# A change to a kernel

A Trainium2 kernel in raw Bass. Each change is traced through the code before it is run; then its result is given, and at the end why.

## The inputs

From the reference program:

~~~python
D_MODEL = 1024
BATCH = 1
SEQ = 512
DEPTH = 1
MLA_HEADS = 8
MLA_NOPE = 64
MLA_ROPE = 32
MLA_QK = MLA_NOPE + MLA_ROPE
MLA_V = 64
Q_LORA = 256
KV_LORA = 128
ROPE_THETA = 10000.0
Q_BLOCK = 128
RWKV_HEADS = 8
RWKV_HEAD = 64
RWKV_WIDTH = RWKV_HEADS * RWKV_HEAD
DECAY_LORA = 64
AAA_LORA = 64
GATE_LORA = 128
RWKV_SLAB = 3 * RWKV_WIDTH + DECAY_LORA + AAA_LORA + GATE_LORA
GN_EPS = 64e-5
IN_SIZES = (Q_LORA, KV_LORA, MLA_ROPE, RWKV_SLAB, D_MODEL, D_MODEL)
D_IN = sum(IN_SIZES)
N_EXPERTS = 32
TOP_K = 4
D_FF = D_MODEL
SWIGLU_LIMIT = 7.0
SWIGLU_ALPHA = 1.702
EXPERT_BLOCK = 128
NORM_EPS = 1e-6
kernel_name = 'hybrid_mla_rwkv7_moe_adaln'
~~~

## The kernel

This version passes the check below. Parts that the changes do not touch are left out, as marked.

~~~python
import math
from contextlib import ExitStack
import concourse.bass as bass
from concourse import mybir
F32 = mybir.dt.float32
F32R = mybir.dt.float32r
BF16 = mybir.dt.bfloat16
I32 = mybir.dt.int32
U32 = mybir.dt.uint32
ALU = mybir.AluOpType
ACT = mybir.ActivationFunctionType
AX_X = mybir.AxisListType.X
P = 128
SEQ, D = 512, 1024
NT, KD = SEQ // P, D // P
HEADS, NOPE, ROPE, DV = 8, 64, 32, 64
QK = NOPE + ROPE
HALF = ROPE // 2
# ... lines 19 to 27 left out
N_EXP, TOP_K, D_FF = 32, 4, 1024
# ... lines 29 to 33 left out
JOBS = 64
# ... lines 35 to 46 left out
        self.sem, self.value, self.count = sem, {n: i + 1 for i, n in enumerate(names)}, 0
# ... lines 48 to 52 left out
    def at(self, name):
        return self.sem, self.value[name]
def names(fmt, n):
    return [fmt.format(i) for i in range(n)]
class Space:
    def __init__(self, nc, ctx, a):
        self.nc, self.ctx, self.a = nc, ctx, a
    def sb(self, ctx, **shapes):
        return [ctx.enter_context(self.nc.sbuf_tensor(f"sb_{name}", shape, dt)) for name, (shape, dt) in shapes.items()]
    def sem(self, ctx, name):
        return ctx.enter_context(self.nc.semaphore(name))
    def steps(self, ctx, name, order):
        return Steps(self.sem(ctx, name), order)
# ... lines 66 to 89 left out
PE_K = 4
LATE = 8
ADA_ORDER = (0, 2, 1, 3)
def phase_adaln(nc, g):
    a = g.a
    with ExitStack() as ctx:
# ... lines 96 to 101 left out
        row_in = [g.sem(ctx, f"ada_row_in{i}") for i in range(4)]
        pool_s = g.steps(ctx, "a_consts", names("c{}", N_CONSTS))
        accs, qs, ks = range(PE_K, KD), range(4), range(KD)
        HALF_K = KD // 2
        vec = g.steps(ctx, "a_vec", ["rows", "cols", "cond"] + names("r{}", PE_K)
                      + [f"a{q}_{k}" for q in (0, 1) for k in accs] + ["mcol0", "gain0"] + [f"a2_{k}" for k in accs] + ["rstd"]
                      + [f"a3_{k}" for k in accs] + ["h0", "h2", "mcol1", "gain1", "h4", "h6"])
# ... lines 109 to 186 left out
        def _(ve):
# ... lines 188 to 199 left out
            def accumulated(q):
# ... lines 201 to 204 left out
                before = g.ada_b_rows[:, q, :]
                for k in accs:
# ... lines 207 to 209 left out
                    before = g.ada_sum[:, q % 2, :]
# ... lines 211 to 297 left out
        for at in (slice(0, 64), slice(64, P)):
# ... lines 299 to 331 left out
def phase_project(nc, g):
    with ExitStack() as ctx:
        tile = ([P, SEQ], F32)
        (g.wa, g.sg, g.not_mu, g.ka, g.rn) = g.sb(ctx, wa=tile, sg=tile, not_mu=([P, NMU], F32), ka=tile, rn=tile)
        quarter = lambda buf, i: buf[:, 2 * i:2 * i + 2, :].rearrange("p a (b n) -> p (a b) n", n=SEQ)
# ... lines 337 to 343 left out
        late_acc, bias_row = g.v[:, 0:2, :], g.v[:, 2:4, :]
        late_in = [g.sem(ctx, f"late_in{i}") for i in range(4)]
        bias_in = [g.sem(ctx, f"late_bias_in{i}") for i in range(2)]
        late_ops = [f"ad{j}{k}" for j in range(LATE) for k in range(KD)]
        late_at, done = {}, 0
# ... lines 349 to 361 left out
        vec = g.steps(ctx, "b_vec", ["not_mu", "no_bias"] + late_at["front"] + [x for n in lerps[:10] for x in [n] + late_at.get(n, [])] + names("kk0{}", 4)
                      + [x for i in f4 for x in forms(i) + ({1: ["v0", "v1"], 2: ["v2", "v3"]}.get(i, []))]
                      + names("bv{}", 4))
# ... lines 365 to 370 left out
        def _(sp):
            def bias(j):
                sp.dma_start(bias_row[0:1, j % 2, :], g.a["ada_b"][:, 512 * (j + 4):512 * (j + 4) + 512]).then_inc(bias_in[j % 2], 16)
            def part(j):
# ... lines 375 to 483 left out
        def _(ve):
# ... lines 485 to 488 left out
            def late(name):
                for n in late_at.get(name, []):
                    j, k = int(n[2]), int(n[3])
                    acc, before = late_acc[:, j % 2, :], bias_row[:, j % 2, :]
# ... lines 493 to 495 left out
                    if k:
                        ve.wait_ge(*vec.at(f"ad{j}{k - 1}"))
                        before = acc
# ... lines 499 to 553 left out
def phase_rwkv(nc, g):
    with ExitStack() as ctx:
        fts, pair = range(FT), range(2)
        UNITS = 2 * NT
# ... lines 558 to 561 left out
        (g.tok, g.square) = g.sb(ctx, tok=([P, 2, NT, 4, P], F32), square=([P, 2, SEQ], F32))
        ysq = g.square
        more_tok = g.ring[:, 2, :].rearrange("p (f t a n) -> p f t a n", f=2, t=NT, a=4)
        def tok(f):
# ... lines 566 to 610 left out
        vec = g.steps(ctx, "c_vec", vec_names)
# ... lines 612 to 748 left out
        def _(po):
            def masked(l, f):
                mask = g.level_mask[:, l:l + 1, :].broadcast_to([P, UNITS, 64])
# ... lines 752 to 801 left out
        def _(ve):
            mask = g.gram_mask[:, :, :].rearrange("p a n -> p (a n)").unsqueeze(1).broadcast_to([P, 4, 128])
# ... lines 804 to 856 left out
def phase_mla(nc, g):
    with ExitStack() as ctx:
        (g.w_q, g.w_kv, g.cT, g.qk, g.sqk, g.rope, g.v_tok, g.probT, g.o_tok, g.ss2, g.ssn, g.stat, g.trig, g.ang, g.turns,
         g.posf, g.junk2, g.tab, g.kr, g.krt, g.small, g.wcol) = g.sb(ctx, w_q=([P, 2, HEADS * QK], F32), w_kv=([P, HEADS * (NOPE + DV)], F32),
# ... lines 861 to 864 left out
             tab=([P, 4, NT, HALF], F32), kr=([P, NT, ROPE], F32), krt=([P, 6, NT, HALF], F32), small=([P, 6, NT], F32), wcol=([P, 2], F32))
# ... lines 866 to 868 left out
        prob = g.qk[:, 0, :, :].rearrange("p h n -> p (h n)").rearrange("p (a n) -> p a n", n=SEQ)
# ... lines 870 to 882 left out
        vec = g.steps(ctx, "d_vec", ["ones", "posf", "ang", "n0", "n1", "n2", "n3"] + [f"r{j}{i}" for j in range(2) for i in range(3)] + ["shift", "cl0", "cl1"]
                      + ["ksq", "kss", "m1", "m2", "vs0", "vs1", "bq", "bk0", "bk1"] + names("tab{}", 4) + names("kc{}", 4) + ["kd0", "kd1", "sv", "kr"]
                      + [x for t in ts for x in [f"{n}{t}" for n in ("red", "c1_", "s2_", "c2_", "s1_", "o1_", "o2_", "rk", "k0_", "k1_", "kr_")]
                         + ([f"tq{t - 1}0", f"tq{t - 1}1", f"fr{t - 1}", f"fs{t - 1}"] if t else []) + [f"rq{t}"]] + ["tq30", "tq31", "fr3", "fs3"]
                      + [x for u in units for x in ([f"ov{u - 3}"] if u >= 3 else []) + [f"mx{u}", f"ng{u}"] + ([f"rs{u - 1}"] if u else []) + ([f"md{late_after[u - 1]}"] if u - 1 in late_after else [])] + [f"rs{len(units) - 1}", f"ov{len(units) - 3}", f"ov{len(units) - 2}", f"ov{len(units) - 1}"])
# ... lines 888 to 900 left out
        last = len(units) - 1
# ... lines 902 to 918 left out
        def _(te):
# ... lines 920 to 923 left out
            def up(t):
# ... lines 925 to 1200 left out
def phase_output(nc, g):
    with ExitStack() as ctx:
# ... lines 1203 to 1206 left out
        ks, ts = range(KD), range(NT)
# ... lines 1208 to 1218 left out
        vec = g.steps(ctx, "e_vec", names("hT{}", 2) + names("ob{}", 4) + ["p0"] + names("ob{}", 8)[4:] + ["p1"]
                      + [x for i in range(4) for x in (f"ga{2 * i}", f"ga{2 * i + 1}", f"p{i + 2}")] + both + names("s{}", 8)[1:] + ["p9"] + evens)
# ... lines 1221 to 1345 left out
        def _(ve):
# ... lines 1347 to 1356 left out
            def gate(x, dst, i):
# ... lines 1358 to 1373 left out
            for i in ks:
# ... lines 1375 to 1377 left out
                ve.wait_ge(*vec.at(f"gb{i}"))
# ... lines 1379 to 1396 left out
class Turns:
    def __init__(self, sem, order):
        self.sem, self.place, self.n, self.done = sem, {s: i + 1 for i, s in enumerate(order)}, len(order), 0
        assert len(self.place) == self.n
    def __call__(self, name):
        self.done += 1
        assert self.place[name] == self.done, (name, self.place[name], self.done)
        return self.sem, 1
    def credit(self):
        return self.sem, self.n
    def at(self, name, turn):
        return self.sem, self.n * turn + (self.n + self.place[name])
    def before(self, name, turn):
        return self.sem, self.n * turn + self.place[name]
G, CAP, STRIP = 3, 96, 32
SLOTS, UP, DOWN = 12, 8, 4
SPARE = SLOTS - UP
BLOCKS = SEQ // CAP + 1
def load_up(g, sp, s, e, k):
    src = g.a["w_gate_up"][0][e, P * k:P * k + P, :]
    sp.dma_start(g.w_raw[:, s, :], src.rearrange("a p n -> p (a n)")).then_inc(g.raw_in[s], 16)
# ... lines 1418 to 1423 stand in the diff
def add_rows(g, po, at, sem):
    po.indirect_dma_start(out=g.out[0], out_offset=bass.IndirectOffsetOnAxis(ap=at, axis=0), in_=g.y[0:CAP, :], in_offset=None,
                          bounds_check=SEQ - 1, oob_is_err=False, compute_op=ALU.add).then_inc(sem, 16)
def phase_route(nc, g):
    with ExitStack() as ctx:
# ... lines 1429 to 1441 stand in the diff
        placed = rows[:, 1536:2048].rearrange("p (t k e) -> p t k e", t=NT, k=TOP_K)
        whole, part = (rows[:, 2048 + 128 * i:2176 + 128 * i].rearrange("p (t e) -> p t e", t=NT) for i in range(2))
        weight = g.weight
        logits = rows[:, 2432:2560].rearrange("p (t e) -> p t e", t=NT)
# ... lines 1446 to 1450 left out
        neg, total, inv = rows[:, 2776:2780], rows[:, 2780:2784], rows[:, 2784:2788]
        ex = rows[:, 2788:2804].rearrange("p (t k) -> p t k", t=NT)
        place, slot_f, job_f = (rows[:, 2804 + 16 * i:2820 + 16 * i] for i in range(3))
        c_row, logitsT = rows[0:1, 2868:2900], rows[:, 3072:3584]
# ... lines 1455 to 1479 stand in the diff
                load_up(g, sp, k, slice(0, 1), k)
# ... lines 1481 to 1486 stand in the diff
            sp.wait_ge(g.h2_out, 16 * NT)
# ... lines 1488 to 1499 stand in the diff
            po.wait_ge(*pool.at("x_slot"))
            po.wait_ge(g.h2_out, 16 * NT)
            po.wait_ge(*vec.at("tok"))
            gather_rows(g, po, g.row_of[0:CAP, 0:1])
            po.tensor_tensor(chosen, choice, wide(g.prob[:, :, :]), ALU.mult).then_inc(*pool("chosen"))
            po.wait_ge(*pool.at("chosen"))
            po.tensor_tensor(weight[:, :, :], chosen[:, :, 0, :], chosen[:, :, 1, :], ALU.add).then_inc(*pool("w1"))
            for name, k, then in (("w1", 2, "w2"), ("w2", 3, "weight")):
                po.wait_ge(*pool.at(name))
                po.tensor_tensor(weight[:, :, :], weight[:, :, :], chosen[:, :, k, :], ALU.add).then_inc(*pool(then))
        @block.scalar
        def _(sc):
            sc.wait_ge(*vec.at("ss"))
            sc.activation(rstd, ss, ACT.Sqrt, bias=g.eps[:, 0:1], scale=1.0 / D).then_inc(*act("std"))
            for k in ks[1::2]:
                sc.wait_ge(*pe.at(f"h{k}"))
                sc.copy(xT[:, k, :], ps[k][:, :]).then_inc(*act(f"h{k}"))
            sc.copy(g.ones_b[:, :], g.ones[:, :]).then_inc(*act("ones_b"))
            sc.copy(g.later_b[:, :], g.later[:, :]).then_inc(*act("later_b"))
# ... lines 1519 to 1530 stand in the diff
                for t in ts:
                    mm = te.transpose(ps[k][:, P * t:P * t + P], g.x[:, t, P * k:P * k + P], g.ident[:, :])
                mm.then_inc(*pe(f"h{k}"))
            def router(k):
                te.wait_ge(*(act if k % 2 else vec).at(f"h{k}"))
                at = slice(N_EXP * (k % 4), N_EXP * (k % 4) + N_EXP)
# ... lines 1537 to 1553 left out
            te.matmul(ps[2][:, 0:N_EXP], g.ones[0:1, :], c_row, start=True, stop=True).then_inc(*pe("cb"))
# ... lines 1555 to 1569 left out
            te.wait_ge(*act.at("later_b"))
# ... lines 1571 to 1578 left out
            te.matmul(ps[5][:, 0:64], g.fourfold[:, :], block_sum[0:N_EXP, 0:64], start=True, stop=True).then_inc(*pe("js"))
            te.matmul(ps[7][:, 0:N_EXP], block_sum[0:N_EXP, :], g.later_b[0:N_EXP, 0:N_EXP], start=True, stop=True).then_inc(*pe("base"))
# ... lines 1581 to 1598 left out
        def _(ve):
# ... lines 1600 to 1629 left out
            then(ve.tensor_reduce(mask_one, choice.rearrange("p t k e -> p t e k"), AX_X, ALU.add), "mask")
            ve.tensor_copy(mask[:, :, :, :], mask_one.unsqueeze(2).broadcast_to([P, NT, 4, N_EXP])).then_inc(*vec("mask2"))
            ve.tensor_copy(g.fourfold[:, :].rearrange("p (a e) -> p a e", a=4), g.later[0:N_EXP, 0:N_EXP].unsqueeze(1).broadcast_to([N_EXP, 4, N_EXP])).then_inc(*vec("later4"))
# ... lines 1633 to 1639 left out
            then(ve.tensor_scalar(part, in_expert, 1.0 / CAP, 0.5 / CAP - 0.5, ALU.mult, ALU.add), "part")
            then(ve.tensor_scalar(whole, part, ROUND, ROUND, ALU.add, ALU.subtract), "whole")
            then(ve.scalar_tensor_tensor(part, whole, float(P - CAP), in_expert, ALU.mult, ALU.add), "spread")
# ... lines 1643 to 1648 left out
            ve.tensor_scalar(g.slot_i[:, :], g.place_i[:, :], P - 1, None, ALU.bitwise_and).then_inc(*vec("slot_i"))
            then(ve.tensor_scalar(g.job_i[:, :], g.place_i[:, :], 7, None, ALU.logical_shift_right), "job_i")
            ve.tensor_copy(slot_f, g.slot_i[:, :]).then_inc(*vec("slot_f"))
            then(ve.tensor_copy(job_f, g.job_i[:, :]), "job_f")
            units = NT * TOP_K
            goal = g.goal[:, :, :].rearrange("p t k -> p (t k)")
            for h in range(2):
                at, n = slice(8 * h, 8 * h + 8), 8
                ve.tensor_tensor(g.in_slot[:, at, 0:CAP], g.iota_row[:, 0:CAP].unsqueeze(1).broadcast_to([P, n, CAP]), slot_f[:, at].unsqueeze(2).broadcast_to([P, n, CAP]),
                                 ALU.is_equal).then_inc(*vec(f"in_slot{h}"))
                then(ve.tensor_tensor(in_job[:, at, :], g.iota_row[:, 0:JOBS].unsqueeze(1).broadcast_to([P, n, JOBS]), job_f[:, at].unsqueeze(2).broadcast_to([P, n, JOBS]),
                                      ALU.is_equal), f"in_job{h}")
                ve.tensor_tensor(g.in_job[:, at, :], in_job[:, at, :], goal[:, at].unsqueeze(2).broadcast_to([P, n, JOBS]), ALU.mult).then_inc(*vec(f"in_tok{h}"))
            ve.wait_ge(*act.at("ex3"))
            then(ve.reciprocal(inv, total), "inv")
            then(ve.tensor_tensor(g.prob[:, :, :], ex, inv.unsqueeze(2).broadcast_to([P, NT, TOP_K]), ALU.mult), "prob")
            share = g.prob[:, :, :].rearrange("p t k -> p (t k)")
            then(ve.tensor_copy(g.prob_hi[:, :], share), "prob_hi")
            ve.tensor_tensor(g.prob_lo[:, :], share, g.prob_hi[:, :].bitcast(F32), ALU.subtract).then_inc(*vec("prob_lo"))
            def shares(a, part):
                return ve.tensor_tensor(g.in_prob[:, :, a, :], in_job, part[:, :].bitcast(F32).unsqueeze(2).broadcast_to([P, units, JOBS]), ALU.mult)
            ve.wait_ge(*vec.at("prob_lo"))
            shares(0, g.prob_hi).then_inc(*vec("in_hi"))
            then(ve.tensor_copy(job_end, ps[5][:, 0:64]), "js")
            jobs = g.iota_row[:, 0:JOBS]
            ve.tensor_tensor(oh_lt, jobs, job_end, ALU.is_ge).then_inc(*vec("jg"))
            ve.wait_ge(*pe.at("tok"))
            then(ve.tensor_scalar(g.row_of[:, :], ps[0][:, 0:JOBS], float(EMPTY), None, ALU.add), "goal")
            ve.tensor_scalar(g.row_of[:, :], g.row_of[:, :], 2, None, ALU.logical_shift_right).then_inc(*vec("tok"))
            ve.wait_ge(*vec.at("prob_lo"))
            shares(1, g.prob_lo).then_inc(*vec("in_lo"))
# ... lines 1680 to 1691 stand in the diff
            ve.tensor_scalar(g.table[0:1, 0:1], ps[5][0:1, 64:65], -1.0, None, ALU.add).then_inc(*vec("nb"))
            then(ve.tensor_copy(g.prob_of[:, :], ps[2][:, 0:JOBS]), "prob0")
            ve.tensor_tensor(g.prob_of[:, :], g.prob_of[:, :], ps[2][:, JOBS:2 * JOBS], ALU.add).then_inc(*vec("prob_of"))
# ... lines 1695 to 1718 stand in the diff
        out_set = g.sem(ctx, "out_set")
        gate = g.mod[:, 3, :]
# ... lines 1721 to 1726 stand in the diff
            return UP + k if k < SPARE else k - SPARE
        def down_slot(q):
            return SPARE + q
        def loaded(s, turn):
            return raw_in[s], 16 * turn + (16 if s >= UP else 32)
        def was_used(s, turn):
            return used[s], (turn if s >= UP else turn + 1)
        def done(s, turn):
            return used[s], turn + 2
        def turned(b, r):
# ... lines 1737 to 1744 stand in the diff
                    load_up(g, sp, up_slot(k), bass.ds(after, 1), k)
                for q in range(DOWN):
                    sp.wait_ge(*was_used(down_slot(q), turn))
                    load_down(g, sp, down_slot(q), bass.ds(e, 1), q, raw_in[down_slot(q)])
            second = sp.value_load(g.table[0:1, 2:3], min_val=0, max_val=N_EXP - 1)
            for k in range(SPARE):
                load_up(g, sp, UP + k, bass.ds(second, 1), k)
            last = last_job(sp)
            rest_of_turn(0, sp.value_load(g.table[0:1, 1:2], min_val=0, max_val=N_EXP - 1), second)
            for i, (t, n) in enumerate(bias_units[NT:]):
# ... lines 1755 to 1766 stand in the diff
            sp.wait_ge(last_stored, 16)
        @block.tensor
        def _(te):
            def features(i):
                for j in range(4):
# ... lines 1772 to 1788 stand in the diff
                    first, last, k = q == 0 and r == 0, q == DOWN - 1 and r == 1, 2 * q + r
                    for j in range(G):
                        for c in range(G):
                            at = slice(STRIP * c, STRIP * c + STRIP)
                            te.matmul(down_bank[j][at, 0:256], g.aT[:, k, at], g.w_raw[:, s, 1024 * r + 256 * j:1024 * r + 256 * j + 256], start=first, stop=last)
# ... lines 1794 to 1796 left out
            def activations_turned(turn, marks):
                te.wait_ge(*vec.before("ac1", turn))
                te.wait_ge(*act.before("xh", turn))
                for b in range(G):
                    if b == 2:
                        te.wait_ge(*vec.before("ac2", turn))
                        te.wait_ge(*vec.before("xl", turn))
# ... lines 1804 to 1807 left out
            def bias_down(group):
                for i, (t, n) in list(enumerate(bias_units))[G * group:G * group + G]:
                    if i >= G:
                        te.wait_ge(*first_vec.at(f"gb{i - G}"))
                    at = slice(N_EXP * t, N_EXP * t + N_EXP)
# ... lines 1813 to 1820 stand in the diff
            te.wait_ge(*first_act.at("xh"))
            te.wait_ge(*first_vec.at("xl"))
            for k in range(UP):
                te.wait_ge(raw_in[k], 16)
                up(k, k).then_inc(used[k], 1)
                if k == 0:
                    for t in ts:
                        mm = te.transpose(turn_bank[0][0:N_EXP, P * t:P * t + P], g.weight[:, t, :], g.ident[:, :])
                    mm.then_inc(*first_pe("wT"))
                    te.wait_ge(*first_act.at("wT"))
                if k in (1, 4, 6):
                    bias_down((k - 1) // 2 if k > 1 else 0)
            te.wait_ge(x_in, 32)
            features(0).then_inc(*first_pe("xt2"))
            features(1).then_inc(*pe.credit())
            te.wait_ge(*first_vec.at("gb5"))
            for _ in range(12):
# ... lines 1838 to 1845 stand in the diff
                te.wait_ge(x_in, 16 * turn + 48)
                te.wait_ge(*act.at("aT", turn))
                te.wait_ge(*vec.at("aT", turn))
                for i in range(2):
                    features(i).then_inc(*pe(f"xt{i}"))
                te.wait_ge(*act.before("y", turn))
                te.wait_ge(*vec.before("y", turn))
                for q in range(DOWN):
                    te.wait_ge(*loaded(down_slot(q), turn))
                    down(down_slot(q), q).then_inc(used[down_slot(q)], 1)
            activations_turned(last, last_pe)
            te.wait_ge(*last_act.at("aT"))
            te.wait_ge(*last_vec.at("aT"))
            te.wait_ge(*act.before("y", last))
            te.wait_ge(*vec.before("y", last))
# ... lines 1861 to 1865 left out
        def _(sc):
            def features_copy():
                for k in range(4):
                    mm = sc.activation(g.xT[:, k, :], turn_bank[0][:, CAP * k:CAP * k + CAP], ACT.Identity, scale=g.mod_cols[:, 1, k:k + 1], bias=g.mod_cols[:, 0, k:k + 1])
                return mm
            def turned_copy():
# ... lines 1872 to 1879 stand in the diff
                    mm = sc.copy(g.y[STRIP * j:STRIP * j + STRIP, 256 * G:D], down_bank[j][CAP:P, 0:256])
                return mm
            last = last_job(sc)
            sc.wait_ge(*first_pe.at("xt0"))
            features_copy().then_inc(*first_act("xh"))
            sc.wait_ge(*first_pe.at("wT"))
# ... lines 1886 to 1902 stand in the diff
                sc.wait_ge(*vec.at("share", turn))
                sc.wait_ge(*done(DOWN_DONE, turn))
                rows().then_inc(*act("y"))
            sc.wait_ge(*last_pe.at("tr0"))
            turned_copy().then_inc(*last_act("aT"))
            sc.wait_ge(*last_vec.at("share"))
            sc.wait_ge(*last_pe.at("d"))
            rows().then_inc(*last_act("y"))
        @block.gpsimd
# ... lines 1912 to 1918 stand in the diff
            gather_rows(g, po, g.row_of[0:CAP, 1:2])
            po.wait_ge(*pe.credit())
# ... lines 1921 to 1928 stand in the diff
                tick(1)
                add_rows(g, po, g.row_now[0:CAP, 0:1], y_out)
            po.wait_ge(*last_vec.at("y"))
# ... lines 1932 to 1939 stand in the diff
                return mm
            def turned_copy():
# ... lines 1942 to 1949 stand in the diff
                halves = lambda x: x[:, b, :].rearrange("p (n r) -> p n r", r=2)
                return ve.scalar_tensor_tensor(out, halves(gated_c), GATED_MAX, halves(up_c), ALU.min, ALU.mult)
            def share(job):
                return ve.tensor_scalar(g.prob_now[:, :], g.prob_of[:, job], 0, None, ALU.add)
            def goal(job):
# ... lines 1955 to 1961 left out
            def turned_rows():
                at = slice(256 * G, D)
                return shared(at, g.y[0:CAP, at])
            def biased(i, t, n):
                at = slice(512 * n, 512 * n + 512)
                ve.tensor_tensor(g.bias_part[:, i % 2, :], down_bank[i % G][:, :], gate[:, at], ALU.mult).then_inc(*first_vec(f"gb{i}"))
# ... lines 1968 to 1985 stand in the diff
                ve.wait_ge(*first_vec.at(f"uc{b}"))
                activated(b).then_inc(*first_vec(f"ac{b}"))
            ve.wait_ge(*pe.credit())
            features_copy().then_inc(*vec.credit())
# ... lines 1990 to 1997 stand in the diff
                    ve.wait_ge(*vec.at(f"uc{b}", turn))
                    activated(b).then_inc(*vec(f"ac{b}"))
                ve.wait_ge(*pe.at("xt1", turn))
                ve.tensor_scalar(g.row[:, :], g.row_of[:, bass.ds(turn + 3, 1)], 0, None, ALU.add).then_inc(*vec("row"))
                features_copy().then_inc(*vec("xl"))
                ve.wait_ge(y_out, 16 * turn + 16)
                share(bass.ds(turn, 1)).then_inc(*vec("share"))
                goal(bass.ds(turn, 1)).then_inc(*vec("goal"))
                ve.wait_ge(*vec.at("share", turn))
                ve.wait_ge(*done(DOWN_DONE, turn))
                wide_rows().then_inc(*vec("yw"))
                ve.wait_ge(*vec.at("yw", turn))
                ve.wait_ge(*act.at("y", turn))
                turned_rows().then_inc(*vec("y"))
            ve.wait_ge(*last_pe.at("tr1"))
            turned_copy().then_inc(*last_vec("aT"))
            ve.wait_ge(y_out, 16 * last + 16)
            share(bass.ds(last, 1)).then_inc(*last_vec("share"))
            goal(bass.ds(last, 1)).then_inc(*last_vec("goal"))
            ve.wait_ge(*last_vec.at("share"))
            ve.wait_ge(*last_pe.at("d"))
            wide_rows().then_inc(*last_vec("yw"))
            ve.wait_ge(*last_vec.at("yw"))
            ve.wait_ge(*last_act.at("y"))
            turned_rows().then_inc(*last_vec("y"))
def decoder_layer(nc, a, out):
    with ExitStack() as ctx:
# ... lines 2025 to 2027 left out
        (g.x, g.mod, g.cols, g.eps, g.ones, g.ident, g.head_ones, g.later, g.iota_row, g.iota_part, g.goal, g.b_router,
         g.w_router, g.w_gain, g.mod_cols, g.squares) = g.sb(ctx, x=([P, NT, D], F32), mod=([P, 4, D], F32), cols=([P, N_ROWS], F32), eps=([P, 2], F32),
             ones=([P, P], F32), ident=([P, P], F32), head_ones=([P, P], F32), later=([P, P], F32),
# ... lines 2031 to 2039 left out
        with ExitStack() as mixer:
# ... lines 2041 to 2051 left out
            phase_project(nc, g)
            phase_rwkv(nc, g)
            rwkv.close()
            (g.oT,) = g.sb(mixer, oT=([P, FT, SEQ], F32))
            phase_mla(nc, g)
# ... lines 2057 to 2069 stand in the diff
            phase_experts(nc, g)
_INS = ["x", "c", "positions", "ada_w", "ada_b", "norm_mix_w", "norm_ffn_w", "w_in",
        "q_a_norm_w", "w_q_up", "kv_a_norm_w", "w_kv_up", "q_norm_w", "k_norm_w", "w_o_mla", "rwkv_mu",
        "rwkv_w0", "rwkv_w2", "rwkv_a0", "rwkv_a2", "rwkv_g2", "rwkv_k_k", "rwkv_k_a", "rwkv_r_k",
        "rwkv_ln_w", "rwkv_ln_b", "rwkv_w_o", "w_out", "w_router", "b_router", "w_gate_up", "b_gate_up",
# ... lines 2075 to 2089 left out
~~~

## The check

Each version is built for the chip and then run in the instruction-level simulator with its race detector on. The run must end, and the outputs must be finite and agree with the reference within bounds. A version can fail by a data race, a semaphore race, a deadlock, NaN or inf, wrong values, a read of memory that it has not written, or a refusal by the build. The simulator fills memory that was never written with NaN and refuses most reads of bytes that still belong to an earlier tile.

## Change 1, to the kernel above

~~~diff
--- before.py
+++ after.py
@@ -1418,6 +1418,8 @@
 def load_down(g, sp, s, e, q, sem):
     src = g.a["w_down"][0][e, 2 * P * q:2 * P * q + 2 * P, :]
     sp.dma_start(g.w_raw[:, s, :], src.rearrange("a (p r) n -> p (a r n)", r=2)).then_inc(sem, 16)
+def load_bias(g, eng, e):
+    eng.dma_start(g.bias_row[0:1, :], g.bias_rows[e, :]).then_inc(g.row_in, 16)
 def gather_rows(g, po, at):
     po.indirect_dma_start(out=g.x_slot[0:CAP, :], out_offset=None, in_=g.h2_rows[:, :], in_offset=bass.IndirectOffsetOnAxis(ap=at, axis=0),
                           bounds_check=SEQ - 1, oob_is_err=False).then_inc(g.x_in, 16)
@@ -1429,13 +1431,15 @@
         area = g.w_raw[:, UP:SLOTS, :].rearrange("p a n -> p (a n)")
         h2 = area[:, 0:NT * D].rearrange("p (t d) -> p t d", t=NT)
         xT = area[:, NT * D:2 * NT * D].rearrange("p (k n) -> p k n", k=KD)
-        (g.bias_raw, g.route_rows, g.top_i, g.slot_i, g.job_i, g.in_slot, g.in_job, g.in_prob, g.prob_hi, g.prob_lo, g.mask, g.ones_b, g.later_b,
-         g.fourfold, g.block_sum) = g.sb(ctx, bias_raw=([P, G, 512], F32), route_rows=([P, NT * D + 256], F32), top_i=([P, NT, 8], U32), slot_i=([P, NT * TOP_K], I32), job_i=([P, NT * TOP_K], I32),
+        (g.route_rows, g.top_i, g.slot_i, g.job_i, g.in_slot, g.in_job, g.in_prob, g.prob_hi, g.prob_lo, g.mask, g.ones_b, g.later_b,
+         g.fourfold, g.block_sum) = g.sb(ctx, route_rows=([P, NT * D + 256], F32), top_i=([P, NT, 8], U32), slot_i=([P, NT * TOP_K], I32), job_i=([P, NT * TOP_K], I32),
              in_slot=([P, NT * TOP_K, P], F32R), in_job=([P, NT * TOP_K, JOBS], F32R), in_prob=([P, NT * TOP_K, 2, JOBS], F32R), prob_hi=([P, NT * TOP_K], F32R), prob_lo=([P, NT * TOP_K], F32R),
              mask=([P, NT, 4, N_EXP], BF16), ones_b=([P, P], BF16), later_b=([P, P], BF16), fourfold=([N_EXP, P], BF16), block_sum=([P, P], BF16))
         rows = g.route_rows[:, :]
         job_end, oh_lt = (rows[:, 64 * i:64 * i + 64] for i in range(2))
         merge = rows[:, 128:160]
+        wide_bias = g.bias[0:N_EXP, :, :].rearrange("p s n -> p (s n)")
+        narrow_bias = g.bias[N_EXP:2 * N_EXP, 0, :]
         mask, block_sum, mask_one = g.mask, g.block_sum, rows[:, 256:384].rearrange("p (t e) -> p t e", t=NT)
         choice = rows[:, 512:1024].rearrange("p (t k e) -> p t k e", t=NT, k=TOP_K)
         chosen = rows[:, 1024:1536].rearrange("p (t k e) -> p t k e", t=NT, k=TOP_K)
@@ -1455,25 +1459,21 @@
         in_job = rows[:, 3072:4096].rearrange("p (u j) -> p u j", j=JOBS)
         ts, ks = range(NT), range(KD)
         pe = g.steps(ctx, "f_pe", names("h{}", KD) + ["c", "cb", "lgT", "lg", "count", "rank", "js", "base", "tok", "prob_of", "table", "total"])
-        act = g.steps(ctx, "f_act", ["std"] + [f"h{k}" for k in ks[1::2]] + ["ones_b", "later_b"] + names("xr{}", NT) + ["bias_even", "bias_hi"] + names("ex{}", NT))
+        act = g.steps(ctx, "f_act", ["std"] + [f"h{k}" for k in ks[1::2]] + ["ones_b", "later_b"] + names("xr{}", NT) + ["bias_up"] + names("ex{}", NT))
         vec = g.steps(ctx, "f_vec", ["ss"] + [f"h{k}" for k in ks[0::2]] + ["rstd", "merge", "c", "lgT", "lg0", "lg"]
                       + names("max{}", NT) + names("mi{}", NT) + ["idx", "neg", "choice", "mask", "mask2", "later4",
                          "b0", "b1", "b2", "b3", "b4", "part", "whole", "spread", "base", "rank", "placed", "place", "place_i", "slot_i", "job_i", "slot_f", "job_f"]
                       + [f"{x}{h}" for h in range(2) for x in ("in_slot", "in_job", "in_tok")]
-                      + ["inv", "prob", "prob_hi", "prob_lo", "in_hi", "js", "jg", "goal", "tok", "in_lo", "je", "lt", "table", "bias_lo00", "bias_lo01", "bias_lo10", "bias_lo11", "tab", "nb", "prob0", "prob_of"])
-        pool = g.steps(ctx, "f_pool", ["pick0", "pick1", "pick2", "no_slot", "x_slot", "chosen", "w1", "w2", "weight"])
+                      + ["inv", "prob", "prob_hi", "prob_lo", "in_hi", "js", "jg", "goal", "tok", "in_lo", "je", "lt", "table", "tab", "nb", "prob0", "prob_of"])
+        pool = g.steps(ctx, "f_pool", ["no_slot", "x_slot", "chosen", "w1", "w2", "weight"])
         bias_in, down_in = g.sem(ctx, "bias_in"), g.sem(ctx, "down_in")
-        pairs = lambda x: x[:, :, :].rearrange("p s (n a) -> p (s n) a", a=2)
         wide = lambda x: x.unsqueeze(3).broadcast_to([P, NT, TOP_K, N_EXP])
         block = ctx.enter_context(nc.Block())
         ps = g.ps
         @block.sync
         def _(sp):
-            for i in range(2):
-                sp.dma_start(g.bias_raw[N_EXP * i:N_EXP * i + N_EXP, :, :], g.a["b_gate_up"][0][:, 0:512 * G].rearrange("e (s n) -> e s n", s=G)).then_inc(bias_in, 16)
-                at = slice(64 + N_EXP * i, 64 + N_EXP * i + N_EXP)
-                for j in range(G):
-                    sp.dma_start(g.bias_raw[at, j, :], g.a["b_gate_up"][0][:, 512 * G:]).then_inc(bias_in, 16)
+            sp.dma_start(wide_bias, g.a["b_gate_up"][0][:, 0:512 * G]).then_inc(bias_in, 16)
+            sp.dma_start(narrow_bias, g.a["b_gate_up"][0][:, 512 * G:]).then_inc(bias_in, 16)
             for t in ts:
                 sp.dma_start(g.b_down[N_EXP * t:N_EXP * t + N_EXP, :], g.a["b_down"][0]).then_inc(down_in, 16)
             for k in ks[:4]:
@@ -1481,6 +1481,9 @@
             for t in ts:
                 sp.wait_ge(*act.at(f"xr{t}"))
                 sp.dma_start(g.h2_rows[P * t:P * t + P, :], h2[:, t, :]).then_inc(g.h2_out, 16)
+            sp.wait_ge(*act.at("bias_up"))
+            sp.dma_start(g.bias_rows[:, 0:512 * G], wide_bias).then_inc(g.bias_out, 16)
+            sp.dma_start(g.bias_rows[:, 512 * G:], narrow_bias).then_inc(g.bias_out, 16)
             for k in ks[4:]:
                 load_up(g, sp, k, slice(0, 1), k)
             sp.wait_ge(down_in, 16 * NT)
@@ -1488,12 +1491,6 @@
             sp.wait_ge(*pe.at("lgT"))
         @block.gpsimd
         def _(po):
-            po.memset(g.pick[:, :], 0.0).then_inc(*pool("pick0"))
-            po.wait_ge(*pool.at("pick0"))
-            po.memset(g.pick[0:64, 0:CAP], 1.0).then_inc(*pool("pick1"))
-            po.wait_ge(*pool.at("pick1"))
-            po.memset(g.pick[64:P, CAP:P], 1.0).then_inc(*pool("pick2"))
-            po.wait_ge(*pool.at("pick2"))
             po.memset(g.in_slot[:, :, CAP:P].bitcast(F32), 0.0).then_inc(*pool("no_slot"))
             po.wait_ge(*pool.at("no_slot"))
             po.memset(g.x_slot[:, :], 0.0).then_inc(*pool("x_slot"))
@@ -1519,12 +1516,16 @@
             sc.wait_ge(*vec.at("rstd"))
             for t in ts:
                 sc.activation(h2[:, t, :], g.x[:, t, :], ACT.Copy, scale=rstd[:, t:t + 1]).then_inc(*act(f"xr{t}"))
-            sc.wait_ge(bias_in, 16 * (2 + 2 * G))
-            sc.copy(pairs(g.bias)[:, :, 0], pairs(g.bias_raw)[:, :, 0]).then_inc(*act("bias_even"))
-            sc.activation(pairs(g.bias)[:, :, 1], pairs(g.bias_raw)[:, :, 1], ACT.Identity, bias=g.ones[:, 0:1]).then_inc(*act("bias_hi"))
+            sc.wait_ge(bias_in, 16 * 2)
+            for part in (wide_bias, narrow_bias):
+                up = part.rearrange("p (n a) -> p n a", a=2)[:, :, 1]
+                mm = sc.activation(up, up, ACT.Identity, bias=g.ones[0:N_EXP, 0:1])
+            mm.then_inc(*act("bias_up"))
             sc.wait_ge(*vec.at("neg"))
             for t in ts:
                 sc.activation(ex[:, t, :], top[:, t, 0:TOP_K], ACT.Exp, bias=neg[:, t:t + 1], accum_out=total[:, t:t + 1]).then_inc(*act(f"ex{t}"))
+            sc.wait_ge(g.bias_out, 16 * 2)
+            load_bias(g, sc, slice(0, 1))
         @block.tensor
         def _(te):
             def features(k):
@@ -1680,12 +1681,6 @@
             then(ve.tensor_tensor(job_end, job_end, block_sum[:, 0:64], ALU.add), "je")
             then(ve.tensor_tensor(job_end, jobs, job_end, ALU.is_lt), "lt")
             ve.tensor_tensor(g.job_of[:, :], oh_lt, job_end, ALU.mult).then_inc(*vec("table"))
-            ve.wait_ge(*act.at("bias_hi"))
-            for i in range(2):
-                at = slice(64 * i + N_EXP, 64 * i + 2 * N_EXP)
-                raw, hi = pairs(g.bias_raw)[at], pairs(g.bias)[at]
-                ve.tensor_tensor(hi[:, :, 0], raw[:, :, 0], hi[:, :, 0].bitcast(F32), ALU.subtract).then_inc(*vec(f"bias_lo{i}0"))
-                ve.scalar_tensor_tensor(hi[:, :, 1], raw[:, :, 1], 1.0, hi[:, :, 1].bitcast(F32), ALU.add, ALU.subtract).then_inc(*vec(f"bias_lo{i}1"))
             ve.wait_ge(*pe.at("table"))
             ve.tensor_copy(g.table[0:1, 1:1 + JOBS], ps[6][0:1, 0:JOBS]).then_inc(*vec("tab"))
             ve.wait_ge(*pe.at("total"))
@@ -1695,24 +1690,25 @@
 GATED_MAX = ALPHA * LIMIT / (1.0 + math.exp(-ALPHA * LIMIT))
 def phase_experts(nc, g):
     with ExitStack() as ctx:
-        (g.xT, g.bias_part, g.aT, g.row, g.tick, g.bias_pick) = g.sb(ctx, xT=([P, KD, CAP], F32), bias_part=([P, 2, 512], F32), aT=([P, KD, CAP], F32), row=([P, 1], I32), tick=([P, 2], F32),
-             bias_pick=([P, P], F32R))
+        (g.xT, g.bias_part, g.aT, g.row, g.tick, g.last_quarter, g.biased) = g.sb(ctx, xT=([P, KD, CAP], F32), bias_part=([P, 2, 512], F32), aT=([P, KD, CAP], F32), row=([P, 1], I32), tick=([P, 3], F32),
+             last_quarter=([P, 512], F32), biased=([P, G, 512], F32))
         ts = range(NT)
         act_out, gated_c, up_c = (g.mod[:, i, 0:256 * G].rearrange("p (b n) -> p b n", b=G) for i in range(3))
         ps = g.ps
         up_bank, down_bank, turn_bank = ps[0:3], ps[3:6], ps[6:8]
-        pe = Turns(g.sem(ctx, "m_pe"), ["tr0", "tr1", "bias", "xt0", "xt1"])
-        act = Turns(g.sem(ctx, "m_act"), ["aT", "gc0", "gc1", "gc2", "xh", "y"])
-        vec = Turns(g.sem(ctx, "m_vec"), ["aT", "bp", "uc0", "ac0", "uc1", "ac1", "uc2", "ac2", "row", "xl", "share", "goal", "yw", "y"])
+        pe = Turns(g.sem(ctx, "m_pe"), ["tr0", "tr1", "xt0", "xt1"])
+        act = Turns(g.sem(ctx, "m_act"), ["aT", "quarter", "gc0", "gc1", "gc2", "xh", "y"])
+        vec = Turns(g.sem(ctx, "m_vec"), ["aT", "ad0", "ad1", "ad2", "uc0", "ac0", "uc1", "ac1", "uc2", "ac2", "row", "xl", "share", "goal", "yw", "y"])
+        pool = Turns(g.sem(ctx, "m_pool"), ["spread"])
         used = [g.sem(ctx, f"used{i}") for i in range(SLOTS)]
         raw_in = g.raw_in
         last_in = [g.sem(ctx, f"last_in{q}") for q in range(DOWN)]
         last_stored = g.sem(ctx, "last_stored")
         ticked = g.sem(ctx, "ticked")
         x_in, y_out = g.x_in, g.sem(ctx, "y_out")
-        first_pe = g.steps(ctx, "first_pe", ["bias", "xt0", "xt1", "wT"] + names("bd{}", 3) + ["xt2"])
-        first_act = g.steps(ctx, "first_act", ["xh", "wT", "gc0", "gc1", "gc2"])
-        first_vec = g.steps(ctx, "first_vec", ["bp0", "y", "xl", "bp1"] + [x for i in range(2 * NT) for x in (f"gb{i}", f"xb{i}")] + [x for b in range(G) for x in (f"uc{b}", f"ac{b}")])
+        first_pe = g.steps(ctx, "first_pe", ["xt0", "xt1", "wT"] + names("bd{}", 3) + ["xt2"])
+        first_act = g.steps(ctx, "first_act", ["xh", "wT", "quarter", "gc0", "gc1", "gc2"])
+        first_vec = g.steps(ctx, "first_vec", ["y", "xl"] + [x for i in range(2 * NT) for x in (f"gb{i}", f"xb{i}")] + names("ad{}", G) + [x for b in range(G) for x in (f"uc{b}", f"ac{b}")])
         last_pe = g.steps(ctx, "last_pe", ["tr0", "tr1", "d"])
         last_act = g.steps(ctx, "last_act", ["aT", "y"])
         last_vec = g.steps(ctx, "last_vec", ["aT", "share", "goal", "yw", "y"])
@@ -1721,6 +1717,8 @@
         bias_units = [(t, n) for n in range(2) for t in ts]
         block = ctx.enter_context(nc.Block())
         UP_DONE, DOWN_DONE = SPARE - 1, UP - 1
+        def expert(eng, job):
+            return eng.value_load(g.table[0:1, bass.ds(job + 1, 1)], min_val=0, max_val=N_EXP - 1)
         def last_job(eng):
             return eng.value_load(g.table[0:1, 0:1], min_val=LEAST_JOBS - 1, max_val=MOST_JOBS - 1)
         def up_slot(k):
@@ -1737,8 +1735,6 @@
             return turn_bank[b // 2][:, 256 * (b % 2) + P * r:256 * (b % 2) + P * r + P]
         @block.sync
         def _(sp):
-            def expert(job):
-                return sp.value_load(g.table[0:1, bass.ds(job + 1, 1)], min_val=0, max_val=N_EXP - 1)
             def rest_of_turn(turn, e, after):
                 for k in range(SPARE, UP):
                     sp.wait_ge(*was_used(up_slot(k), turn))
@@ -1755,12 +1751,12 @@
                 sp.wait_ge(*first_vec.at(f"xb{NT + i}"))
                 sp.dma_start(g.out[0, P * t:P * t + P, :], g.x[:, t, :]).then_inc(out_set, 16)
             with sp.Fori(1, last) as turn:
-                e, after = expert(turn), expert(turn + 1)
+                e, after = expert(sp, turn), expert(sp, turn + 1)
                 for k in range(SPARE):
                     sp.wait_ge(*was_used(up_slot(k), turn))
                     load_up(g, sp, up_slot(k), bass.ds(after, 1), k)
                 rest_of_turn(turn, e, after)
-            e = expert(last)
+            e = expert(sp, last)
             for q in range(DOWN):
                 sp.wait_ge(*was_used(UP + q, last))
                 load_down(g, sp, UP + q, bass.ds(e, 1), q, last_in[q])
@@ -1772,17 +1768,13 @@
                     k = 4 * i + j
                     mm = te.transpose(turn_bank[i][:, CAP * j:CAP * j + CAP], g.x_slot[0:CAP, P * k:P * k + P], g.ident[0:CAP, 0:CAP])
                 return mm
-            def bias_rows():
-                for b in range(G):
-                    mm = te.matmul(up_bank[b][:, :], g.bias_pick[:, :], g.bias[:, b, :], start=True, stop=False)
-                return mm
             def up(s, k):
-                last = k == UP - 1
+                first, last = k == 0, k == UP - 1
                 for r in range(G):
                     for c in range(G):
                         at = slice(STRIP * c, STRIP * c + STRIP)
-                        te.matmul(up_bank[r][at, :], g.xT[:, k, at], g.w_raw[:, s, 512 * r:512 * r + 512], start=False, stop=last)
-                    mm = te.matmul(up_bank[r][CAP:P, :], g.xT[:, k, STRIP * r:STRIP * r + STRIP], g.w_raw[:, s, 512 * G:2048], start=False, stop=last)
+                        te.matmul(up_bank[r][at, :], g.xT[:, k, at], g.w_raw[:, s, 512 * r:512 * r + 512], start=first, stop=last)
+                    mm = te.matmul(up_bank[r][CAP:P, :], g.xT[:, k, STRIP * r:STRIP * r + STRIP], g.w_raw[:, s, 512 * G:2048], start=first, stop=last)
                 return mm
             def down(s, q):
                 for r in range(2):
@@ -1813,8 +1805,8 @@
                     mm = te.matmul(down_bank[i % G][:, :], g.wT[at, :], g.b_down[at, 512 * n:512 * n + 512], start=True, stop=True)
                 mm.then_inc(*first_pe(f"bd{group}"))
             last = last_job(te)
-            te.wait_ge(*first_vec.at("bp0"))
-            bias_rows().then_inc(*first_pe("bias"))
+            for _ in range(20):
+                te.matmul(down_bank[2][:, 0:P], g.ones[:, :], g.ones[:, :], start=True, stop=True)
             te.wait_ge(x_in, 16)
             for i in range(2):
                 features(i).then_inc(*first_pe(f"xt{i}"))
@@ -1838,8 +1830,6 @@
                 te.matmul(down_bank[2][:, 0:P], g.ones[:, :], g.ones[:, :], start=True, stop=True)
             with te.Fori(0, last) as turn:
                 activations_turned(turn, pe)
-                te.wait_ge(*vec.before("bp", turn))
-                bias_rows().then_inc(*pe("bias"))
                 for k in range(UP):
                     te.wait_ge(*loaded(up_slot(k), turn))
                     up(up_slot(k), k).then_inc(used[up_slot(k)], 1)
@@ -1872,8 +1862,10 @@
                 sc.activation(g.aT[:, 0:4, :], turn_bank[0][:, :].rearrange("p (k n) -> p k n", k=4)[:, :, 0:CAP], ACT.Copy, scale=1.0 / ALPHA)
                 both = turn_bank[0][:, :].rearrange("p (b r n) -> p r b n", b=2, r=2)
                 return sc.activation(g.aT[:, 6:8, 0:2 * STRIP].rearrange("p r (b n) -> p r b n", b=2), both[:, :, :, CAP:P], ACT.Copy, scale=1.0 / ALPHA)
+            def quarter():
+                return sc.copy(g.bias[CAP:P, :, :], g.last_quarter[CAP:P, :].unsqueeze(1).broadcast_to([STRIP, G, 512]))
             def gated(b):
-                gate = up_bank[b][:, :].rearrange("p (n a) -> p n a", a=2)[:, :, 0]
+                gate = g.biased[:, b, :].rearrange("p (n a) -> p n a", a=2)[:, :, 0]
                 return sc.activation(gated_c[:, b, :], gate, ACT.Silu, scale=ALPHA)
             def rows():
                 for j in range(G):
@@ -1886,17 +1878,24 @@
             for t in ts:
                 mm = sc.copy(g.wT[N_EXP * t:N_EXP * t + N_EXP, :], turn_bank[0][0:N_EXP, P * t:P * t + P])
             mm.then_inc(*first_act("wT"))
-            sc.wait_ge(used[UP - 1], 1)
+            sc.wait_ge(*pool.credit())
+            quarter().then_inc(*first_act("quarter"))
+            load_bias(g, sc, bass.ds(sc.value_load(g.table[0:1, 2:3], min_val=0, max_val=N_EXP - 1), 1))
             for b in range(G):
+                sc.wait_ge(*first_vec.at(f"ad{b}"))
                 gated(b).then_inc(*first_act(f"gc{b}"))
             sc.wait_ge(*first_pe.at("xt2"))
             features_copy().then_inc(*act.credit())
             with sc.Fori(0, last) as turn:
                 sc.wait_ge(*pe.at("tr0", turn))
                 turned_copy().then_inc(*act("aT"))
-                sc.wait_ge(*done(UP_DONE, turn))
+                sc.wait_ge(*pool.at("spread", turn))
+                sc.wait_ge(*vec.before("ad2", turn))
+                quarter().then_inc(*act("quarter"))
+                load_bias(g, sc, bass.ds(expert(sc, turn + 2), 1))
                 sc.wait_ge(*vec.before("ac2", turn))
                 for b in range(G):
+                    sc.wait_ge(*vec.at(f"ad{b}", turn))
                     gated(b).then_inc(*act(f"gc{b}"))
                 sc.wait_ge(*pe.at("xt0", turn))
                 features_copy().then_inc(*act("xh"))
@@ -1912,7 +1911,12 @@
         def _(po):
             def tick(i):
                 po.tensor_tensor(g.tick[:, i:i + 1], g.ones[:, 0:1], g.ones[:, 0:1], ALU.mult).then_inc(ticked, 1)
+            def spread():
+                po.partition_broadcast(g.bias[:, :, :].rearrange("p b n -> p (b n)"), g.bias_row[0:1, 0:512 * G])
+                return po.partition_broadcast(g.last_quarter[:, :], g.bias_row[0:1, 512 * G:])
             last = last_job(po)
+            po.wait_ge(g.row_in, 16)
+            spread().then_inc(*pool.credit())
             po.wait_ge(*first_vec.at("y"))
             add_rows(g, po, g.row_of[0:CAP, JOBS - 1:JOBS], y_out)
             po.wait_ge(*first_pe.at("xt1"))
@@ -1921,8 +1925,14 @@
             gather_rows(g, po, g.row_of[0:CAP, 2:3])
             po.wait_ge(out_set, 16 * NT)
             with po.Fori(0, last) as turn:
+                po.wait_ge(g.row_in, 16 * turn + 32)
+                po.wait_ge(*vec.before("ad2", turn))
+                po.wait_ge(*act.before("quarter", turn))
+                po.wait_ge(ticked, 3 * turn + 1)
+                tick(2)
+                spread().then_inc(*pool("spread"))
                 po.wait_ge(*vec.at("row", turn))
-                po.wait_ge(ticked, 2 * turn + 1)
+                po.wait_ge(ticked, 3 * turn + 2)
                 tick(0)
                 gather_rows(g, po, g.row[0:CAP, 0:1])
                 po.wait_ge(*vec.at("y", turn))
@@ -1932,8 +1942,6 @@
             add_rows(g, po, g.row_now[0:CAP, 0:1], last_stored)
         @block.vector
         def _(ve):
-            def bias_pick(job):
-                return ve.tensor_scalar(g.bias_pick[:, :], g.pick[:, :], g.job_of[:, job], None, ALU.mult)
             def features_copy():
                 for k in range(4, KD):
                     mm = ve.tensor_scalar(g.xT[:, k, :], turn_bank[1][:, CAP * (k - 4):CAP * (k - 4) + CAP], g.mod_cols[:, 1, k:k + 1], g.mod_cols[:, 0, k:k + 1], ALU.mult, ALU.add)
@@ -1942,8 +1950,10 @@
                 one = turn_bank[1][:, 0:256].rearrange("p (r n) -> p r n", r=2)
                 ve.tensor_scalar(g.aT[:, 4:6, :], one[:, :, 0:CAP], 1.0 / ALPHA, None, ALU.mult)
                 return ve.tensor_scalar(g.aT[:, 6:8, 2 * STRIP:CAP], one[:, :, CAP:P], 1.0 / ALPHA, None, ALU.mult)
+            def added(b):
+                return ve.tensor_tensor(g.biased[:, b, :], up_bank[b][:, :], g.bias[:, b, :], ALU.add)
             def clipped(b):
-                ups = up_bank[b][:, :].rearrange("p (n a) -> p n a", a=2)[:, :, 1]
+                ups = g.biased[:, b, :].rearrange("p (n a) -> p n a", a=2)[:, :, 1]
                 return ve.tensor_scalar(up_c[:, b, :], ups, LIMIT + 1.0, 1.0 - LIMIT, ALU.min, ALU.max)
             def activated(b):
                 out = act_out[:, b, :].rearrange("p (r n) -> p n r", r=2)
@@ -1968,18 +1978,19 @@
                 ve.wait_ge(*first_vec.at(f"gb{i}"))
                 ve.tensor_tensor(g.x[:, t, at], g.x[:, t, at], g.bias_part[:, i % 2, :], ALU.add).then_inc(*first_vec(f"xb{i}"))
             last = last_job(ve)
-            bias_pick(slice(0, 1)).then_inc(*first_vec("bp0"))
             ve.memset(g.unused[:, 2:3], 0.0).then_inc(ticked, 1)
             ve.memset(g.y[0:CAP, :], 0.0).then_inc(*first_vec("y"))
             ve.wait_ge(*first_pe.at("xt1"))
             features_copy().then_inc(*first_vec("xl"))
-            ve.wait_ge(*first_pe.at("bias"))
-            bias_pick(slice(1, 2)).then_inc(*first_vec("bp1"))
             for i, (t, n) in enumerate(bias_units):
                 ve.wait_ge(*first_pe.at(f"bd{i // G}"))
                 if i >= 2:
                     ve.wait_ge(*first_vec.at(f"xb{i - 2}"))
                 biased(i, t, n)
+            ve.wait_ge(*first_act.at("quarter"))
+            ve.wait_ge(used[UP - 1], 1)
+            for b in range(G):
+                added(b).then_inc(*first_vec(f"ad{b}"))
             for b in range(G):
                 ve.wait_ge(*first_act.at(f"gc{b}"))
                 clipped(b).then_inc(*first_vec(f"uc{b}"))
@@ -1990,8 +2001,10 @@
             with ve.Fori(0, last) as turn:
                 ve.wait_ge(*pe.at("tr1", turn))
                 turned_copy().then_inc(*vec("aT"))
-                ve.wait_ge(*pe.at("bias", turn))
-                bias_pick(bass.ds(turn + 2, 1)).then_inc(*vec("bp"))
+                ve.wait_ge(*act.at("quarter", turn))
+                ve.wait_ge(*done(UP_DONE, turn))
+                for b in range(G):
+                    added(b).then_inc(*vec(f"ad{b}"))
                 for b in range(G):
                     ve.wait_ge(*act.at(f"gc{b}", turn))
                     clipped(b).then_inc(*vec(f"uc{b}"))
@@ -2057,13 +2070,14 @@
             phase_output(nc, g)
         with ExitStack() as moe:
             (g.w_raw, g.bias, g.b_down, g.job_of, g.table, g.prob_of, g.row_of, g.place_i, g.prob, g.wT, g.weight, g.unused, g.x_slot, g.y, g.row_now,
-             g.prob_now, g.pick) = g.sb(
-                moe, w_raw=([P, SLOTS, 2048], F32), bias=([P, G, 512], F32R), b_down=([P, D], F32), job_of=([P, JOBS], F32),
+             g.prob_now, g.bias_row) = g.sb(
+                moe, w_raw=([P, SLOTS, 2048], F32), bias=([P, G, 512], F32), b_down=([P, D], F32), job_of=([P, JOBS], F32),
                 table=([1, JOBS + 1], I32), prob_of=([P, JOBS], F32), row_of=([P, JOBS], I32), place_i=([P, NT * TOP_K], I32), prob=([P, NT, TOP_K], F32),
                 wT=([P, P], F32), weight=([P, NT, N_EXP], F32), unused=([P, 8], F32), x_slot=([P, D], F32), y=([P, D], F32), row_now=([P, 1], I32),
-                prob_now=([P, 1], F32), pick=([P, P], F32))
+                prob_now=([P, 1], F32), bias_row=([1, 2 * D_FF], F32))
             g.raw_in = [g.sem(moe, f"raw_in{i}") for i in range(SLOTS)]
-            g.h2_out = g.sem(moe, "h2_out")
+            g.h2_out, g.bias_out, g.row_in = g.sem(moe, "h2_out"), g.sem(moe, "bias_out"), g.sem(moe, "row_in")
+            g.bias_rows = nc.dram_tensor("bias_rows", (N_EXP, 2 * D_FF), F32, kind="Internal").ap()
             g.x_in = g.sem(moe, "x_in")
             g.h2_rows = nc.dram_tensor("h2_rows", (SEQ, D), F32, kind="Internal").ap()
             phase_route(nc, g)
~~~

### Trace

1. The hunks, in order:
   - `load_bias` DMAs `g.bias_rows[e, :]` into `g.bias_row` and adds 16 to `row_in`.
   - Route: `bias_raw`, the `pick` memsets and the hi/lo split go. `wide_bias` is `bias[0:32]` (1536 columns) and `narrow_bias` is `bias[32:64, 0]` (512). Both are loaded, given +1 on odd columns, stored to DRAM `bias_rows` (`bias_out`), and expert 0's row is loaded.
   - Experts: new `last_quarter`, `biased`, a third `tick` column, Turns `pool`, and new step lists.
   - PE: `bias_rows()` matmuls go, `up` takes `start=first`, and 20 filler matmuls go to `down_bank[2]`.
   - ACT: `quarter`, the next bias load, and `gated` reading `biased`.
   - Pool: `spread` before the loop and in it, and tick counts of 3 per turn.
   - DVE: `added`, `clipped` from `biased`, and the `UP_DONE` wait moved here.
   - Allocations: `bias` becomes F32, `bias_row` is `[1, 2048]`, `pick` goes.

2. Route, first reads. Are the bias bytes written before the activation? `sc.wait_ge(bias_in, 16 * 2)` matches exactly two DMAs, of 32x1536 and 32x512. The input at partitions 32..63 takes `g.ones[0:N_EXP, 0:1]` from partitions 0..31. Every value there is 1, and the operand has its own start partition, so the sum is right. The Trainium skill does not give a ScalarE rule that forbids the different start.

3. `mm.then_inc(*act("bias_up"))` rides on the second activation. The skill's PSUM page calls the ScalarE queue strict FIFO, and its engine-attached update fires on completion, so the first has also finished. The list order `xr0..3, bias_up, ex0..3` equals the issue order. SP waits for `bias_up`, then stores 2048 columns in two pieces. No cycle arises, since `bias_in` comes from DMAs SP issued earlier.

4. DRAM order. `bias_rows` is read by ACT's DMA after `sc.wait_ge(g.bias_out, 16 * 2)`, the full count of both stores. The DMA page says a dependent DMA needs the full increment awaited by its issuer, and that is done. The same wait shows the stores have finished reading `g.bias`. Pool's overwrite follows `row_in >= 16`, which follows that DMA.

5. Job indices. `table[0,1+j]` is job j's expert. Load 0 takes expert 0, as `load_up(..., slice(0, 1), k)` does for job 0. Load 1 reads `table[0:1, 2:3]`, job 1. Loop turn t runs `up` for job t+1. Its spread waits `row_in >= 16t+32`, so it consumes load t+1, job t+1. ACT then loads job t+2 through `expert(sc, turn + 2)`, index t+3.

6. Does the last index leave the table? With t = last-1 the index is last+2. Jobs are at most 32 + 2016/96 = 53, so last is at most 52 and the index 54, below 65. `tab` writes 64 entries from index 1. For a job past the end, `job_of` is zero for all experts; the matmul that forms the table is left out. The row loaded then is never spread.

7. `pool` has n = 1. The prologue credits 1; `pool.at("spread", t)` is t+2, so turn 0 waits for 2 and turn 10 for 12. On `bias_row`, ACT's load t+2 comes after that wait, thus after both broadcasts read it. Only one load is in flight, so partial DMA counts of two loads cannot mix.

8. Does the increment on only the second broadcast cover the first? Each Pool core takes its instructions in order, and completion needs all eight cores, so every core has finished its share of the first. The broadcasts write different tensors and neither reads the other's output. ACT's `quarter` overwrites partitions 96..127 after `spread`, which settles the write-write pair.

9. `g.bias` reuse. `vec` has 16 names with `ad2` at 4, so `before("ad2", t)` is 16t+4. At t=0 the credit of 16 covers it; at t=1 it is 20, turn 0's `ad2`. `act` has 7, with `quarter` at 2: `before` is 7t+2, and the credit of 7 covers turn 0. Pool waits for both before rewriting `bias` and `last_quarter`. DVE waits `act.at("quarter", t)` before reading.

10. PSUM. DVE's `added` waits `used[UP - 1] >= 1` first, then `done(UP_DONE, t)` = `used[3] >= t+2`. Slot 3 is incremented once in the prologue and then by k=7 of each turn, so all eight groups are complete. Could PE restart a bank still being read? `activations_turned` waits `vec.before("ac2", turn)`, and `ac2` is issued after `ad2`. That closes the place left by the removed `bp` wait.

11. `start=first`: each bank gets four 32-partition outputs, at 0, 32, 64 and 96. The PSUM page limits clearing to the bank and the quadrants written, so none clears another. Rows 96..127 of bank r hold the last column quarter, which is what `quarter` puts there for every b. Layout and values agree. The fillers in `down_bank[2]` precede `bias_down` on the same engine, which overwrites with `start=True`.

12. `biased`: `gated(b)` follows `ad{b}`; `clipped(b)` follows `gc{b}`, hence also its own earlier write. The next turn's `added` comes after DVE waited `gc` and `uc`. `gated_c` keeps its `ac2` guard.

13. Ticks: the memset gives 1, then three per turn. At turn 0 the waits are 1 and 2; at turn t, 3t+1 and 3t+2, with the counts already issued. Removing the `pick` chain leaves the pool list equal to its issue order.

14. Loop cycle? ACT waits for spread t; Pool needs the preceding row load, `ad2`, `quarter`, and its own earlier `vec.y`. None needs a later action of ACT in turn t. In the prologue, DVE waits `quarter`, ACT waits the Pool credit, Pool waits `row_in` loaded in route. It moves.

15. Space. Route loses 6144 bytes and moe gains 8192-512, a net of 1536. Experts' tiles gain about 7.5 KiB, but they come to about 18 KiB against route's 40 KiB, so route is the peak of the two. The outer shapes are partly left out, so the total cannot be formed. The build rules for `partition_broadcast` with 1536 elements are not stated by the Trainium skill.

16. Weighing: the riskiest new access is Pool's rewrite of `g.bias` against DVE's reads, closed by `po.wait_ge(*vec.before("ad2", turn))`. No printed line fails. The remaining doubt is a build refusal over the broadcast or space. The forecast is a pass.

Verdict before the run: it passes the check (chance of passing: 77 in 100).

### Result

The version failed with a semaphore race.

~~~text
SemaphoreRace: The program ends on core 0 but no engine of the core is ordered after these semaphore increments. Wait for each on core 0 before the program ends (a plain Pool drain also waits for Pool's own DMAs):
  semaphore $161 row_in: Activation (I-7652) (incremented it to 528)
~~~

## Trying a fix

The message says that ACT's increment taking `row_in` to 528 is followed by no engine before the program ends. 528 is 33 loads of 16. Route issues one, the prologue one, and each of the `last` turns one, so the total is 16 * (last + 2), which makes `last` 31. Pool waits for 16 in the prologue and for `16 * turn + 32` in the loop; at turn 30 that is 512. The load issued in that turn is for job `last + 1`, which is never spread, so nobody waits for it. Step 6 saw the unused row, not its unawaited completion. The line `load_bias(g, sc, bass.ds(expert(sc, turn + 2), 1))` set it off. A repair has to wait for `16 * last + 32` after the loop; ACT issues the load and already holds `last`.

~~~diff
--- before.py
+++ after.py
@@ -1908,4 +1908,5 @@
             sc.wait_ge(*last_pe.at("d"))
             rows().then_inc(*last_act("y"))
+            sc.wait_ge(g.row_in, 16 * last + 32)
         @block.gpsimd
         def _(po):
~~~

The added wait counts every increment of `row_in`: 16 * 31 + 32 is 528, so ACT ends ordered after the last load. It cannot deadlock, because that load has already been issued and waits for nothing later. A wait on a register expression of this form already stands on DVE for `y_out`. No memory is added. The remaining risk is a fault that this message hid, such as wrong values; the message names no other semaphore. Chance of passing: 88 in 100.

The patched version passed the check.

The run confirms that the added wait clears the reported race and that no other fault stood behind it in this check; the patched version was not run on a chip. It cures the fault: ACT cannot end before the last `load_bias` has landed. The whole change is kept, and only ACT's tail now waits. The same wait could stand on SP beside `sp.wait_ge(last_stored, 16)`. The try's "has to wait" was too strict: leaving out the load in the last turn would also remove the unawaited increment.

## Why change 1 failed

The deciding rule comes from the message: some engine must be ordered after every DMA's increment before the program ends. Before the change `row_in` did not exist, and the biases' DMAs were awaited in full through `bias_in`.

On a chip (not run), the stray row feeds no output. The DMA page says that only the full increment shows landing, and that a DMA semaphore must be 0 at first use.

The trace in hindsight. Step 6 reached the place and stopped: "The row loaded then is never spread." It treated an unused row as harmless, after checking the table index and the entry for a job past the end. It never asked who waits for that DMA's 16, although step 5 had already matched each turn's wait with its load.

Step 7 closed `row_in` on the reuse of `bias_row` and on one load being in flight. Neither covers the end of the program. Step 14 looked for a cycle only. Step 16 weighed the rewrite of `g.bias` and a build refusal over the broadcast or space, and its sentence "No printed line fails" was false.

The printed kernel shows the needed habit: the final output DMA has its own `last_stored`, and SP ends with `sp.wait_ge(last_stored, 16)`. The failing version had no like line for `row_in`; the patched version has one at ACT's end. The turn counts in steps 9 and 13 and the byte sums in step 15 hold on recount.

To carry over. When a change adds a prefetching DMA inside a loop, total its increments over prologue and all turns and compare that with the highest value any engine waits for. A last prefetch that nobody consumes must either not be issued or have some engine of the core ordered after its increment before the program ends. A wait for the full count gives that order, and by the message a plain Pool drain gives it for Pool's own DMAs. The same rule holds for a DMA's increment outside a loop.
